# A change to a kernel

A Trainium2 kernel in raw Bass. Each change is traced through the code before it is run; then its result is given, and at the end why.

## The inputs

From the reference program:

~~~python
D_MODEL = 1024
BATCH = 1
SEQ = 256
DEPTH = 2
D_MIX = D_MODEL
D_FF = 2816
NORM_EPS = 1e-6
CONV_W = 4
A_WIDTH = 384
A_HEADS = 6
A_HEAD_DIM = A_WIDTH // A_HEADS
LRU_C = 8.0
B_WIDTH = 384
B_HEADS = 6
B_HEAD_DIM = B_WIDTH // B_HEADS
B_GROUPS = 2
B_STATE = 128
B_CHUNK = 128
B_CONV_DIM = B_WIDTH + 2 * B_GROUPS * B_STATE
B_IN = B_WIDTH + B_CONV_DIM + B_HEADS
C_WIDTH = 256
C_GROUPS = 4
C_GROUP_DIM = C_WIDTH // C_GROUPS
C_CHUNK = 128
IN_COLS = 2 * A_WIDTH + B_IN + 2 * C_WIDTH
RET_HEADS = 4
RET_QK_DIM = 128
RET_V_DIM = 128
RET_CHUNK = 128
MLA_HEADS = 8
MLA_NOPE = 64
MLA_ROPE = 32
MLA_V = 64
Q_LORA = 256
KV_LORA = 128
Q_BLOCK = 128
ROPE_THETA = 10000.0
EPS = 1e-6
RET_Q_W = RET_HEADS * RET_QK_DIM
RET_V_W = RET_HEADS * RET_V_DIM
IN_SPLITS = [RET_Q_W, RET_Q_W, RET_V_W, RET_V_W, Q_LORA, KV_LORA, MLA_ROPE]
IN_WIDTH = sum(IN_SPLITS)
IN_OFFSETS = list(np.cumsum(IN_SPLITS)[:-1])
MIX_WIDTH = RET_HEADS * RET_V_DIM + MLA_HEADS * MLA_V
def setup_inputs(seed=0):
    out = dict(first_inputs(seed))
    for name, value in second_inputs(seed + 1).items():
        if name != "x":
            out[name + "_2"] = value
    return out
def setup_inputs(seed=0):
    import zlib
    import numpy as np
    out = dict(_drawn_inputs(seed))
    spreads = {}
    factors = {'lru_b_r': 8.0,
     'lru_b_i': 8.0,
     'sgu_ln_g': 3.407,
     'sgu_ln_b': 8.0,
     'ffn1_norm_2': 8.0,
     'mix_norm_2': 4.255,
     'ret_head_norm_2': 8.0,
     'q_lat_norm_2': 8.0,
     'kv_lat_norm_2': 8.0,
     'qn_nope_2': 8.0,
     'qn_rope_2': 8.0,
     'kn_nope_2': 8.0,
     'kn_rope_2': 8.0,
     'ffn2_norm_2': 8.0}
    for name, (base, spread) in spreads.items():
        noise = np.random.default_rng([zlib.crc32(name.encode()), seed]).standard_normal(out[name].shape)
        drawn = base * np.exp(spread * noise) if base else spread * noise
        out[name] = __import__('jax').numpy.asarray(drawn.astype(out[name].dtype))
    for name, factor in factors.items():
        out[name] = (out[name] * factor).astype(out[name].dtype)
    return out
~~~

## The kernel

This version passes the check below. Parts that the changes do not touch are left out, as marked.

~~~python
import numpy as np
import concourse.bass as bass
import concourse.mybir as mybir
from concourse.alu_op_type import AluOpType as ALU
F32 = mybir.dt.float32
F32R = mybir.dt.float32r
I32 = mybir.dt.int32
ACT = mybir.ActivationFunctionType
AX = mybir.AxisListType
P = 128
T = 256
D = 1024
# ... lines 13 to 24 left out
STAGES = [("ffn", 0), ("mix1", 0), ("ffn", 1), ("ffn", 2), ("mix1", 1), ("ffn", 3),
          ("ffn", 4), ("mix2", 0), ("ffn", 5), ("ffn", 6), ("mix2", 1), ("ffn", 7)]
FFN_STAGE = [e for e, (k, _) in enumerate(STAGES) if k == "ffn"]
# ... lines 28 to 30 left out
UNITS_OF = {"ffn": FFN_UNITS, "mix1": MIX1_UNITS, "mix2": MIX2_UNITS}
FIRST_UNIT = [sum(UNITS_OF[k] for k, _ in STAGES[:e]) for e in range(len(STAGES) + 1)]
# ... lines 33 to 40 left out
def unit_gains():
    out = [None] * UNITS
    for e in FFN_STAGE:
        for j in range(CHUNKS):
            for q in range(4):
                out[FIRST_UNIT[e] + 6 * j + q] = (e, 2 * q)
# ... lines 47 to 52 stand in the diff
        if kind == "ffn":
            out += [1024] * FFN_UNITS
        elif kind == "mix1":
            out += [2 * ZDT_W] * 4 + [1024] * 25
        else:
            out += [2 * LAT_W] * 4 + [1024] * 4 + [UQ_W] * 2 + [1024] * 21
    return out
def columns(spec):
    at, out = 0, {}
# ... lines 62 to 73 left out
CONST, CONST_COLS = columns([
    ("ident", 128), ("upper", 128), ("later", 128), ("mask", 256), ("decay", 512),
    ("decay2", 512), ("inv", 80)])
def constants():
    c = np.zeros((P, CONST_COLS), np.float32)
    def put(name, a):
        at, n = CONST[name]
        c[:, at:at + n] = np.asarray(a, np.float32).reshape(P, n)
    i = np.arange(P)
    put("ident", np.eye(P))
# ... lines 84 to 100 left out
    def up(self):
        self.raised += 1
        return self.sem, 1
    def at(self, n):
        return self.sem, n
class Steps:
    def __init__(self, nc, name, table, first):
        self.sem, self.name, self.table, self.first, self.raised = (
            nc.alloc_semaphore(name), name, table, first, 0)
# ... lines 110 to 113 left out
    def at(self, step, turn):
        return self.sem, 1 if self.first else self.table[self.name, step, turn]
class Signals:
    def __init__(self, nc, table, first):
# ... lines 118 to 146 left out
        self.x_ready = [Signal(nc, f"x_ready_{t}") for t in two]
# ... lines 148 to 150 left out
        self.xn_ready = [Signal(nc, f"x_normed_{t}") for t in two]
        self.x_turned = [Signal(nc, f"x_turned_{t}") for t in two]
        self.x_high = [Signal(nc, f"x_high_{t}") for t in two]
        self.x_split = [Signal(nc, f"x_split_{t}") for t in two]
        self.pe = Steps(nc, "mixer_tensor", table, first)
        self.act = Steps(nc, "mixer_scalar", table, first)
        self.vec = Steps(nc, "mixer_vector", table, first)
        self.pool = Steps(nc, "mixer_gpsimd", table, first)
        self.freed = {}
class Memory:
    def __init__(self, nc):
# ... lines 162 to 164 left out
        self.xh, self.xl = sb("xh", [P, KD, T], F32R), sb("xl", [P, KD, T], F32R)
# ... lines 166 to 170 left out
        self.gpre = sb("gpre", [P, len(STAGES), KD])
# ... lines 172 to 178 left out
        self.cols = 17392
        self.scratch = sb("scratch", [P, self.cols])
        self.place = 0
        bank = [nc.alloc_psum_tensor(f"ps_{n}", [P, 512], F32)
                for n in ("acc00", "acc01", "acc10", "acc11", "gu0", "gu1", "tr0", "tr1")]
        self.acc = [[bank[0], bank[1]], [bank[2], bank[3]]]
        self.gu, self.tr = bank[4:6], bank[6:8]
# ... lines 186 to 194 left out
    def carve(self, at, *shape):
        n = int(np.prod(shape))
        assert at + n <= self.cols, (at, shape)
# ... lines 198 to 207 left out
        at, n = CONST[name]
        return self.const[:, at:at + n]
    def p1(self, name):
        at, n = P1[name]
        return self.params[:, at:at + n]
    def p2(self, name):
        at, n = P2[name]
# ... lines 215 to 246 left out
class Mixer2:
    def __init__(self, m):
        self.gg = m.carve(0, 2, 512)
        self.turn = m.carve(0, 2, 512)
        at = m.place
# ... lines 252 to 270 left out
        self.small = m.carve(m.cols - 240, 240)
        def cut(at, n):
            return self.small[:, at:at + n]
        assert end <= m.cols - 240, end
# ... lines 275 to 279 left out
        self.sum = cut(124, 16).rearrange("p (t n) -> p t n", t=2)
# ... lines 281 to 284 left out
        self.kr = m.carve(m.cols - 240 + 174, 2, 32)
        self.cT_h = m.fr[:, 0:768].rearrange("p (k t) -> p k t", k=3)
        self.cT_l = m.fr[:, 768:1536].rearrange("p (k t) -> p k t", k=3)
def tok(t):
    return slice(t * P, (t + 1) * P)
# ... lines 290 to 295 left out
def by_head(a, n):
    return a.rearrange("p (h d) -> p h d", h=n)
# ... lines 298 to 301 left out
def tensor_program(nc, m, s, m1, m2):
    pe = nc.tensor
    ident = m.C("ident")
    def split_weights(u, lo, n):
        slot = u % RING
        return m.wh[:, slot, lo:lo + n], m.wl[:, slot, lo:lo + n]
    def product(out, xh, xl, weights, start, stop):
        wh, wl = weights
        pe.matmul(out, xh, wh, start=start, stop=False)
        pe.matmul(out, xh, wl, start=False, stop=False)
        return pe.matmul(out, xl, wh, start=False, stop=stop)
# ... lines 313 to 338 stand in the diff
            k = 2 * q + kk
            p = product(m.gu[t][:, :], m.xh[:, k, tok(t)], m.xl[:, k, tok(t)],
                        split_weights(u, 512 * kk, 512), k == 0, k == KD - 1)
        if q == 3:
            p.then_inc(*s.gu_done[t].up())
            if t == 1:
                s.freed[u] = s.gu_done[t].at(s.gu_done[t].raised)
        elif t == 1:
            release(p, u, s.unit_free)
    def turn_hidden(f, j, t):
        pe.wait_ge(*s.hid_done[t].at(11 * f + j + 1))
        for i in range(2):
            p = pe.transpose(m.tr[t][:, i * P:(i + 1) * P], m.hid[:, t, i * P:(i + 1) * P], ident)
        p.then_inc(*s.turned[t].up())
    def down(f, j, t, half):
        place = hidden_place(j, t)
        pe.wait_ge(*s.hid_low[t].at(11 * f + j + 1))
        for i in range(2):
# ... lines 357 to 359 left out
            p = product(m.acc[t][half][:, :], m.hh[:, place, tok(i)], m.hl[:, place, tok(i)],
                        split_weights(u, 512 * half, 512), j == 0 and i == 0, j == LAST and i == 1)
            if j == LAST and i == 1:
                p.then_inc(*s.acc_done[t].up())
                s.freed[u] = s.acc_done[t].at(s.acc_done[t].raised)
            elif t == 1 and half == 1:
# ... lines 366 to 373 stand in the diff
            p = product(out[:, 0:width], m.xh[:, k, tok(t)], m.xl[:, k, tok(t)],
                        split_weights(u, kk * width, width), k == 0, k == KD - 1)
        if q == 3:
            p.then_inc(*s.pe.done(*step))
            if t == 1:
                s.freed[u] = s.pe.at(*step)
        elif t == 1:
            release(p, u, s.unit_free)
    def out_part(e, t, u, n, xh, xl):
        if t == 0:
            pe.wait_ge(*s.low_done.at(u + 1))
        for half in range(2):
            p = product(m.acc[t][half][:, :], xh, xl, split_weights(u, 512 * half, 512), n == 0,
# ... lines 387 to 392 left out
    def begin():
        turn_x(0, 0, 0)
        turn_x(0, 0, 1)
        turn_x(0, 1, 0)
# ... lines 397 to 400 left out
        turn_x(0, 1, 1)
# ... lines 402 to 424 left out
    def post(f, e):
# ... lines 426 to 439 left out
        turn_x(e, 0, 0)
        turn_x(e, 0, 1)
# ... lines 442 to 447 left out
        turn_x(e, 1, 0)
        gate_up(f + 1, 0, 0, 3)
        turn_x(e, 1, 1)
# ... lines 451 to 457 left out
    def plain(f, e):
# ... lines 459 to 473 left out
        turn_x(e, 0, 0)
        down(f, LAST, 1, 0)
        down(f, LAST, 1, 1)
        turn_x(e, 1, 0)
        turn_x(e, 0, 1)
        gate_up(f + 1, 0, 0, 0)
        turn_x(e, 1, 1)
# ... lines 481 to 508 left out
    def mix1(f, e):
        l = mixer_turn(e)
# ... lines 511 to 514 left out
        def tile(n, out):
# ... lines 516 to 518 left out
            for k in range(KD):
                w = slice(k * P, (k + 1) * P)
                pe.matmul(out, wh[:, w], m.xh[:, k, :], start=k == 0, stop=False)
                pe.matmul(out, wh[:, w], m.xl[:, k, :], start=False, stop=False)
                p = pe.matmul(out, wl[:, w], m.xh[:, k, :], start=False, stop=k == KD - 1)
            p.then_inc(*done(f"tile{n}", l))
            s.freed[u] = s.pe.at(f"tile{n}", l)
        def turn_three(source, bank, step):
            for j in range(3):
                p = pe.transpose(bank[:, j * P:(j + 1) * P], source(j), ident)
            p.then_inc(*done(step, l))
        def spatial(t):
            pe.wait_ge(*G.at("w_s", l))
            pe.wait_ge(*G.at(f"vn{t}", l))
            for g in range(4):
                p = pe.matmul(m.tr[t][:, 64 * g:64 * g + 64], m.p1("w_s")[:, g * P:(g + 1) * P],
                              m1.vu[:, t, 64 * g:64 * g + 64], start=True, stop=True)
            p.then_inc(*done(f"mixed{t}", l))
        def turn_spatial(t):
            pe.wait_ge(*V.at(f"sg{t}", l))
            for j in range(2):
                p = pe.transpose(m.tr[t][:, T + j * P:T + (j + 1) * P], m1.sg[:, t, j * P:(j + 1) * P], ident)
            p.then_inc(*done(f"sg turned{t}", l))
        def decay_sums():
# ... lines 543 to 546 left out
            for h in range(6):
                bank = (m.acc[0][0], m.acc[0][1], m.acc[1][0])[h // 2]
                for c in range(2):
                    at = T * (h % 2) + P * c
                    p = pe.matmul(bank[:, at:at + P], m1.ad[:, 6 * c + h:6 * c + h + 1].broadcast_to([P, P]),
                                  m.C("upper"), start=True, stop=True)
            p.then_inc(*done("heads", l))
        def lru_gates():
# ... lines 555 to 558 left out
            for n in range(6):
                w = m.p1(("w_r", "w_i")[n // 3])[:, (n % 3) * P:(n % 3 + 1) * P]
                bank = (m.acc[0][0], m.acc[0][1], m.acc[1][0])[n // 2]
                p = pe.matmul(bank[:, T * (n % 2):T * (n % 2) + T], w, conv[:, n % 3, :], start=True,
                              stop=True)
            p.then_inc(*done("lru gates", l))
        def chunk_scores():
# ... lines 566 to 568 left out
            for g in range(2):
                for c in range(2):
                    pe.matmul(m.tr[0][:, (2 * g + c) * P:(2 * g + c + 1) * P], conv[:, 3 + g, tok(c)],
                              conv[:, 5 + g, tok(c)], start=True, stop=True)
            for g in range(2):
                p = pe.transpose(m.tr[1][:, tok(g)], conv[:, 3 + g, 0:P], ident)
            p.then_inc(*done("cb", l))
        def turn_inputs(t):
            pe.wait_ge(*A.at("silu x", l))
            turn_three(lambda j: conv[:, 7 + j, tok(t)], m.gu[t], f"x turned{t}")
        def chunk_state():
            pe.wait_ge(*G.at("xdec", l))
            pe.wait_ge(*A.at("b_tok", l))
            for g in range(2):
                p = pe.matmul(m.tr[1][:, 192 * g:192 * g + 192], m1.b_tok[:, tok(g)],
                              m1.xdec[:, 192 * g:192 * g + 192], start=True, stop=True)
            p.then_inc(*done("state", l))
        def chunk_outputs(t):
# ... lines 587 to 589 left out
            for h in range(6):
                p = pe.matmul(m.gu[t][:, 64 * h:64 * h + 64], m1.diff[:, h, tok(t)],
                              m1.xdt[:, t, 64 * h:64 * h + 64], start=True, stop=True)
            p.then_inc(*done(f"y{t}", l))
        def from_state():
            pe.wait_ge(*A.at("state", l))
            pe.wait_ge(*V.at("cb", l))
            for g in range(2):
                p = pe.matmul(m.tr[0][:, 192 * g:192 * g + 192], conv[:, 5 + g, P:T],
                              m1.state[:, 192 * g:192 * g + 192], start=True, stop=True)
            p.then_inc(*done("y_off", l))
        def turn_normed(t):
            pe.wait_ge(*V.at(f"yn{t}", l))
            turn_three(lambda j: m1.y[:, t, j * P:(j + 1) * P], (m.tr[1], m.gu[0])[t], f"yn turned{t}")
        def zdt_part(t, q):
            part(e, t, zdt, q, ZDT_W, m.gu[t], True, (f"zdt{t}", l))
        def vu_part(t, q):
            part(e, t, vu, q, 512, m.tr[t], False, (f"vu{t}", l))
# ... lines 608 to 613 left out
        def output(t, n):
# ... lines 615 to 622 left out
            if k < 3:
                out_part(e, t, out + n, n, m.xh[:, k, tok(t)], m.xl[:, k, tok(t)])
            else:
                out_part(e, t, out + n, n, m1.mix_h[:, k - 3, tok(t)], m1.mix_l[:, k - 3, tok(t)])
# ... lines 627 to 633 left out
        turn_hidden(f, LAST, 0)
        down(f, LAST - 1, 1, 1)
        down(f, LAST, 0, 0)
        down(f, LAST, 0, 1)
        gate_up(f, LAST, 1, 0)
        gate_up(f, LAST, 1, 1)
# ... lines 640 to 647 stand in the diff
        vu_part(0, 0)
        zdt_part(0, 1)
        zdt_part(0, 2)
        vu_part(0, 1)
        zdt_part(0, 3)
        vu_part(0, 2)
        turn_x(e, 1, 0)
        turn_x(e, 1, 1)
# ... lines 656 to 706 left out
        turn_x(e + 1, 0, 0)
        output(1, 6)
        turn_x(e + 1, 0, 1)
# ... lines 710 to 713 left out
        turn_x(e + 1, 1, 0)
        turn_x(e + 1, 1, 1)
# ... lines 716 to 723 left out
    def mix2(f, e):
        turn = mixer_turn(e)
# ... lines 726 to 746 left out
        def turn_latent(t):
            pe.wait_ge(*V.at(f"lat{t}", turn))
            for j in range(3):
                p = pe.transpose(m.tr[t][:, j * P:(j + 1) * P], m2.lat[:, t, j * P:(j + 1) * P], ident)
            p.then_inc(*done(f"lat turned{t}", turn))
        def up_queries(t, i):
# ... lines 753 to 758 left out
            xh, xl = m2.cT_h[:, i, tok(t)], m2.cT_l[:, i, tok(t)]
            product(m.acc[0][0][:, :], xh, xl, split_weights(uq + i, 0, 512), i == 0, i == 1)
            p = product(m.acc[0][1][:, 0:256], xh, xl, split_weights(uq + i, 512, 256), i == 0, i == 1)
# ... lines 762 to 765 left out
            elif t == 1:
                release(p, uq + i, s.unit_free)
        def up_keys(t):
# ... lines 769 to 772 left out
            xh, xl = m2.cT_h[:, 2, tok(t)], m2.cT_l[:, 2, tok(t)]
            product(m.acc[1][0][:, :], xh, xl, split_weights(uq + 2, 0, 512), True, True)
            p = product(m.acc[1][1][:, :], xh, xl, split_weights(uq + 2, 512, 512), True, True)
# ... lines 776 to 778 left out
        def turn_heads(t, source, banks, step):
            for h in range(8):
                p = pe.transpose(banks[h // 4][0:96, (h % 4) * P:(h % 4 + 1) * P],
                                 source[:, t, 96 * h:96 * h + 96], ident)
            p.then_inc(*done(step, turn))
        def turn_queries(t):
# ... lines 785 to 787 left out
            turn_heads(t, m2.q, m.acc[0] if t else m.tr, f"q turned{t}")
        def turn_keys(t):
            pe.wait_ge(*G.at(f"k{t}", turn))
            pe.wait_ge(*A.at("v1" if t else "qT0", turn))
            turn_heads(t, m2.k, m.acc[1] if t else m.tr, f"k turned{t}")
        def turn_four(source, bank, step):
            for j in range(4):
                p = pe.transpose(bank[:, j * P:(j + 1) * P], source[:, j * P:(j + 1) * P], ident)
            p.then_inc(*done(step, turn))
        def turn_rotary(t, which):
# ... lines 798 to 800 left out
            turn_four(m2.rkq[:, t, which, :], (m.acc[0] if t else m.tr)[which], f"{name} turned{t}")
        def scores(t, heads, banks, step):
            n = (t + 1) * P
            for i, h in enumerate(heads):
                at = i * n
                p = pe.matmul(banks[at // 512][:, at % 512:at % 512 + n], m2.q_t[0:96, h, tok(t)],
                              m2.k_t[0:96, h, 0:n], start=True, stop=True)
            p.then_inc(*done(step, turn))
        def scores_first():
# ... lines 810 to 812 left out
            scores(0, range(8), m.tr, "s0")
# ... lines 814 to 820 left out
        def turn_weights(t, part):
# ... lines 822 to 827 left out
            for h in range(8) if t == 0 else range(4 * part, 4 * part + 4):
                for c in range(t + 1):
                    p = pe.transpose(m.tr[i // 4][:, (i % 4) * P:(i % 4 + 1) * P], m2.s[t][:, h, tok(c)],
                                     ident)
                    i += 1
            p.then_inc(*done(f"p turned{t}{part}", turn))
        def values(t):
            pe.wait_ge(*A.at("pT11" if t else "pT0", turn))
            pe.wait_ge(*(A.at("g0", turn) if t else V.at("max10", turn)))
            bank = m.gu[0] if t else m.acc[1][0]
            for h in range(8):
                for c in range(t + 1):
                    p = pe.matmul(bank[:, 64 * h:64 * h + 64], m2.p_t[t][:, h, tok(c)],
                                  m2.v[:, c, 64 * h:64 * h + 64], start=c == 0, stop=c == t)
            p.then_inc(*done(f"o{t}", turn))
        def retain(t):
# ... lines 844 to 849 left out
            for c in range(t + 1):
                for h in range(4):
                    p = pe.matmul(banks[c][:, h * P:(h + 1) * P], m2.rk_t[:, h, tok(c)],
                                  m2.rq_t[:, h, tok(t)], start=True, stop=True)
            p.then_inc(*done(f"r{t}", turn))
        def retained(t):
# ... lines 856 to 859 left out
            bank = m.gu[1] if t else m.acc[1][1]
            for h in range(4):
                for c in range(t + 1):
                    p = pe.matmul(bank[:, h * P:(h + 1) * P], m2.sd[:, c + t, h * P:(h + 1) * P],
# ... lines 864 to 871 left out
        def output(t, n):
# ... lines 873 to 878 left out
            out_part(e, t, out + n, n, m.xh[:, k, tok(t)], m.xl[:, k, tok(t)])
# ... lines 880 to 890 left out
        gate_up(f, LAST, 1, 3)
        down(f, LAST, 0, 0)
        turn_hidden(f, LAST, 1)
        down(f, LAST, 0, 1)
        down(f, LAST, 1, 0)
# ... lines 896 to 901 stand in the diff
        turn_x(e, 1, 1)
        lat_part(0, 2)
        lat_part(0, 3)
        lat_part(1, 0)
        lat_part(1, 1)
# ... lines 907 to 983 left out
        turn_x(e + 1, 0, 0)
# ... lines 985 to 987 left out
        turn_x(e + 1, 0, 1)
# ... lines 989 to 992 left out
        turn_x(e + 1, 1, 0)
        turn_x(e + 1, 1, 1)
# ... lines 995 to 1009 left out
def scalar_program(nc, m, s, m1, m2, aps):
    act, go = nc.scalar, nc.scalar.activation
    widths, gains = unit_widths(), unit_gains()
    at_unit = [0]
    def split(n):
        for _ in range(n):
# ... lines 1016 to 1021 left out
            if gains[u]:
                e, k = gains[u]
                go(m.wh[:, u % RING, 0:512], m.raw[:, u % RAW, 0:512], ACT.Copy, scale=m.gpre[:, e, k:k + 1])
                a = go(m.wh[:, u % RING, 512:1024], m.raw[:, u % RAW, 512:1024], ACT.Copy,
                       scale=m.gpre[:, e, k + 1:k + 2])
            else:
                a = go(m.wh[:, u % RING, 0:widths[u]], m.raw[:, u % RAW, 0:widths[u]], ACT.Copy)
# ... lines 1029 to 1037 left out
        go(m.mg[:, t, 512 * half:512 * half + 512], m.acc[t][half][:, :], ACT.Square, scale=scale,
           accum_out=m.pss[:, t, half:half + 1]).then_inc(*s.post_squared[t].up())
    def x_squares(e, t, half):
        if e:
            act.wait_ge(*s.x_ready[t].at(2 * (e - 1) + half + 1))
        elif t:
# ... lines 1044 to 1052 stand in the diff
        if j == 0:
            act.wait_ge(*s.x_rms[t].at(FFN_STAGE[f] + 1))
        go(m.s[:, t, :], m.gu[t][:, 0:CW], ACT.Silu, scale=m.xr[:, t:t + 1]).then_inc(*s.silu_done[t].up())
    def hidden_high(f, j, t):
        act.wait_ge(*s.turned[t].at(11 * f + j + 1))
        go(m.hh[:, hidden_place(j, t), :], m.tr[t][:, 0:CW], ACT.Copy).then_inc(*s.hid_high[t].up())
    def load_gain(e):
        if e:
            act.wait_ge(*s.x_ready[1].at(2 * e))
        act.dma_start(m.gpost[:, :], aps["post_gains"][e]).then_inc(s.post_gain_loaded, 16)
    def load_params(e):
        kind, l = STAGES[e]
        name, n = ("params1", P1_COLS) if kind == "mix1" else ("params2", P2_COLS)
        act.dma_start(m.params[:, 0:n], aps[name][l]).then_inc(s.params_loaded, 16)
    def load_row(e):
        mixer = m1 if STAGES[e][0] == "mix1" else m2
        act.dma_start(mixer.row, aps["gain_rows"][mixer_turn(e)]).then_inc(s.row_loaded, 16)
    def begin():
        split(1)
        x_high(0, 0, 0)
# ... lines 1073 to 1077 left out
        x_high(0, 0, 1)
        x_high(0, 1, 0)
# ... lines 1080 to 1086 left out
        x_high(0, 1, 1)
# ... lines 1088 to 1113 left out
    def post(f, e):
# ... lines 1115 to 1126 left out
        x_high(e, 0, 0)
        x_squares(e, 0, 0)
        hidden_high(f, LAST, 1)
        x_high(e, 0, 1)
# ... lines 1131 to 1137 left out
        x_high(e, 1, 0)
        x_high(e, 1, 1)
# ... lines 1140 to 1146 left out
    def plain(f, e):
# ... lines 1148 to 1159 left out
        x_high(e, 0, 0)
# ... lines 1161 to 1164 left out
        x_high(e, 1, 0)
        x_high(e, 1, 1)
        x_high(e, 0, 1)
# ... lines 1168 to 1183 left out
    def mix1(f, e):
        l = mixer_turn(e)
# ... lines 1186 to 1189 left out
        def gelu_vu(t):
            act.wait_ge(*E.at(f"vu{t}", l))
            go(m1.vu[:, t, :], m.tr[t][:, :], ACT.Gelu_apprx_tanh).then_inc(*done(f"vu{t}", l))
# ... lines 1193 to 1214 left out
        def decay_steps(g):
            act.wait_ge(*V.at("cs", l))
            act.wait_ge(*E.at("heads", l))
            for h in range(2 * g, 2 * g + 2):
                bank = (m.acc[0][0], m.acc[0][1], m.acc[1][0])[h // 2]
                for c in range(2):
                    at = T * (h % 2) + P * c
                    a = go(m1.diff[:, h, tok(c)], bank[:, at:at + P], ACT.Relu, scale=-1.0,
# ... lines 1223 to 1228 left out
        def sg_high(t):
            act.wait_ge(*E.at(f"sg turned{t}", l))
            go(m1.mix_h[:, 3:5, tok(t)], by_head(m.tr[t][:, T:2 * T], 2), ACT.Copy).then_inc(
                *done(f"sg high{t}", l))
        def sigmoids():
            act.wait_ge(*E.at("lru gates", l))
            for n in range(6):
                out = (m1.r, m1.i)[n // 3][:, n % 3, :]
                bank = (m.acc[0][0], m.acc[0][1], m.acc[1][0])[n // 2]
                a = go(out, bank[:, T * (n % 2):T * (n % 2) + T], ACT.Sigmoid,
# ... lines 1239 to 1261 left out
        def yn_high(t):
            act.wait_ge(*E.at(f"yn turned{t}", l))
            go(m1.mix_h[:, 0:3, tok(t)], by_head((m.tr[1], m.gu[0])[t][:, 0:384], 3),
               ACT.Copy).then_inc(*done(f"yn high{t}", l))
# ... lines 1266 to 1273 left out
        def b_out():
            act.wait_ge(*E.at("cb", l))
            go(m1.b_tok, m.tr[1][:, 0:T], ACT.Copy).then_inc(*done("b_tok", l))
        def state_out():
            act.wait_ge(*E.at("state", l))
            go(m1.state, m.tr[1][:, 0:384], ACT.Copy).then_inc(*done("state", l))
        def lru_high():
            act.wait_ge(*s.pool.at("lru out", l))
            act.wait_ge(*E.at("tile12", l))
            go(m.xh[:, 0:3, :], m1.r, ACT.Copy).then_inc(*done("lru high", l))
# ... lines 1284 to 1290 left out
        post_squares(e, 0, 0)
        split(1)
        post_squares(e, 0, 1)
        x_squares(e, 0, 0)
        x_squares(e, 0, 1)
# ... lines 1296 to 1308 stand in the diff
        split(1)
        silu_z(0)
        table(GELU)
        x_high(e, 1, 0)
        split(1)
        split(1)
        x_high(e, 1, 1)
# ... lines 1316 to 1386 left out
        x_high(e + 1, 0, 0)
        split(1)
        x_high(e + 1, 0, 1)
# ... lines 1390 to 1395 left out
        x_high(e + 1, 1, 0)
        x_squares(e + 1, 1, 1)
        x_high(e + 1, 1, 1)
# ... lines 1399 to 1405 left out
    def mix2(f, e):
        turn = mixer_turn(e)
# ... lines 1408 to 1414 left out
        def latent_high(t):
            act.wait_ge(*E.at(f"lat turned{t}", turn))
            for i in range(3):
                a = go(m2.cT_h[:, i, tok(t)], m.tr[t][:, i * P:(i + 1) * P], ACT.Copy,
                       scale=m.p2("lat")[:, i:i + 1])
            a.then_inc(*done(f"lat high{t}", turn))
        def rotary_out(t, which):
            name = ("rk", "rq")[which]
            act.wait_ge(*E.at(f"{name}{t}", turn))
            go(m2.rkq[:, t, which, :], m.gu[t][:, :], ACT.Copy).then_inc(*done(f"{name}{t}", turn))
# ... lines 1425 to 1430 left out
        def value_out(t):
            act.wait_ge(*E.at(f"up{t}", turn))
            go(m2.v[:, t, :], m.acc[1][1][:, :], ACT.Copy).then_inc(*done(f"v{t}", turn))
# ... lines 1434 to 1438 left out
        def heads_out(t, banks, out, scale, wait, step):
            act.wait_ge(*E.at(wait, turn))
            for i in range(2):
                src = banks[i][0:96, :].rearrange("p (h t) -> p h t", h=4)
                a = go(out[0:96, 4 * i:4 * i + 4, tok(t)], src, ACT.Copy, **scale)
            a.then_inc(*done(step, turn))
        def queries_out(t):
            act.wait_ge(*V.at("gqk", turn))
            heads_out(t, m.acc[0] if t else m.tr, m2.q_t, {"scale": m2.gqk[0:96, 0:1]}, f"q turned{t}",
                      f"qT{t}")
        def keys_out(t):
            heads_out(t, m.acc[1] if t else m.tr, m2.k_t, {}, f"k turned{t}", f"kT{t}")
        def weights(t, part):
            act.wait_ge(*V.at(f"max{t}{part}", turn))
            n = (t + 1) * P
            for h in range(8) if t == 0 else range(4 * part, 4 * part + 4):
                a = go(m2.s[t][:, h, 0:n], m2.s[t][:, h, 0:n], ACT.Exp, bias=m2.mx[:, t, h:h + 1],
                       accum_out=m2.sum[:, t, h:h + 1])
            a.then_inc(*done(f"p1{part}" if t else "p0", turn))
        def weights_out(t, part):
            act.wait_ge(*E.at(f"p turned{t}{part}", turn))
            n = 4 // (t + 1)
            for i, bank in enumerate(m.tr):
                h = 4 * part + i * n
                a = go(m2.p_t[t][:, h:h + n, :], bank[:, :].rearrange("p (h t) -> p h t", h=n), ACT.Copy)
            a.then_inc(*done(f"pT1{part}" if t else "pT0", turn))
        def rotary_turned(t, which):
            name = ("rk", "rq")[which]
            act.wait_ge(*E.at(f"{name} turned{t}", turn))
            go((m2.rk_t, m2.rq_t)[which][:, :, tok(t)], by_head((m.acc[0] if t else m.tr)[which][:, :], 4),
               ACT.Copy).then_inc(*done(f"{name}T{t}", turn))
        def retention_values(t):
            act.wait_ge(*E.at(f"rv{t}", turn))
            go(m2.rv[:, t, :], m.gu[t][:, :], ACT.Copy).then_inc(*done(f"rv{t}", turn))
# ... lines 1473 to 1476 left out
        def attended_high(t):
            act.wait_ge(*E.at(f"o turned{t}", turn))
            act.wait_ge(*E.at(f"rg{t}", turn))
            go(m.xh[:, 4:8, tok(t)], by_head((m.gu[0] if t else m.acc[1][0])[:, :], 4), ACT.Copy).then_inc(
                *done(f"o high{t}", turn))
        def retained_high(t):
            act.wait_ge(*E.at(f"y turned{t}", turn))
            act.wait_ge(*E.at(f"rg{t}", turn))
            go(m.xh[:, 0:4, tok(t)], by_head((m.gu[1] if t else m.acc[1][1])[:, :], 4), ACT.Copy).then_inc(
# ... lines 1486 to 1500 left out
        split(1)
        silu(f, LAST, 1)
        table(EXP)
        hidden_high(f, LAST, 1)
        x_squares(e, 0, 0)
# ... lines 1506 to 1513 stand in the diff
        x_high(e, 1, 1)
        split(1)
        latent_squares(0)
        latent_squares(1)
        split(1)
# ... lines 1519 to 1579 left out
        x_high(e + 1, 0, 0)
# ... lines 1581 to 1583 left out
        x_high(e + 1, 0, 1)
# ... lines 1585 to 1589 left out
        x_high(e + 1, 1, 0)
        split(1)
        x_high(e + 1, 1, 1)
# ... lines 1593 to 1609 left out
def vector_program(nc, m, s, m1, m2):
    vec = nc.vector
    tt, ts, stt = vec.tensor_tensor, vec.tensor_scalar, vec.scalar_tensor_tensor
    widths, gains = unit_widths(), unit_gains()
    at_unit = [0]
    def split(n):
        for _ in range(n):
# ... lines 1617 to 1621 left out
            if gains[u]:
                e, k = gains[u]
                stt(m.wl[:, u % RING, 0:512], m.raw[:, u % RAW, 0:512], m.gpre[:, e, k:k + 1],
                    m.wh[:, u % RING, 0:512].bitcast(F32), ALU.mult, ALU.subtract)
                v = stt(m.wl[:, u % RING, 512:1024], m.raw[:, u % RAW, 512:1024], m.gpre[:, e, k + 1:k + 2],
                        m.wh[:, u % RING, 512:1024].bitcast(F32), ALU.mult, ALU.subtract)
            else:
                v = tt(m.wl[:, u % RING, 0:w], m.raw[:, u % RAW, 0:w], m.wh[:, u % RING, 0:w].bitcast(F32),
                       ALU.subtract)
            v.then_inc(*s.low_done.up())
            at_unit[0] += 1
    def post_scale(e, t, half):
        vec.wait_ge(s.post_gain_loaded, 16 * e)
        vec.wait_ge(*s.post_squared[t].at(2 * (e - 1) + half + 1))
        cols = slice(512 * half, 512 * half + 512)
        tt(m.mg[:, t, cols], m.acc[t][half][:, :], m.gpost[:, cols], ALU.mult).then_inc(
# ... lines 1638 to 1642 left out
    def post_add(e, t, half):
        vec.wait_ge(*s.post_rms[t].at(e))
        vec.wait_ge(*s.post_scaled[t].at(2 * (e - 1) + half + 1))
        cols = slice(512 * half, 512 * half + 512)
        stt(m.x[:, t, cols], m.mg[:, t, cols], m.pr[:, t:t + 1], m.x[:, t, cols], ALU.mult,
            ALU.add).then_inc(*s.x_ready[t].up())
    def update(e, t, half):
        cols = slice(512 * half, 512 * half + 512)
        vec.wait_ge(*s.acc_done[t].at(2 * (e - 1) + half + 1))
        stt(m.x[:, t, cols], m.acc[t][half][:, :], ADD_SCALE[e], m.x[:, t, cols], ALU.mult,
            ALU.add).then_inc(*s.x_ready[t].up())
    def x_mean(e, t):
# ... lines 1655 to 1672 stand in the diff
            ALU.mult).then_inc(*s.hid_done[t].up())
    def hidden_low(f, j, t):
        vec.wait_ge(*s.hid_high[t].at(11 * f + j + 1))
        place = hidden_place(j, t)
        tt(m.hl[:, place, :], m.tr[t][:, 0:CW], m.hh[:, place, :].bitcast(F32), ALU.subtract).then_inc(
            *s.hid_low[t].up())
    def begin():
        x_low(0, 0, 0)
# ... lines 1681 to 1684 left out
        x_low(0, 1, 0)
        x_low(0, 0, 1)
# ... lines 1687 to 1692 left out
        x_low(0, 1, 1)
# ... lines 1694 to 1710 left out
    def post(f, e):
# ... lines 1712 to 1725 left out
        x_low(e, 0, 0)
# ... lines 1727 to 1729 left out
        x_low(e, 0, 1)
# ... lines 1731 to 1737 left out
        x_low(e, 1, 0)
        split(1)
        x_mean(e, 1)
        x_low(e, 1, 1)
# ... lines 1742 to 1747 left out
    def plain(f, e):
# ... lines 1749 to 1762 left out
        x_low(e, 0, 0)
# ... lines 1764 to 1766 left out
        x_low(e, 1, 0)
        split(1)
        x_low(e, 1, 1)
        x_low(e, 0, 1)
# ... lines 1771 to 1790 left out
    def mix1(f, e):
        l = mixer_turn(e)
# ... lines 1793 to 1799 left out
        def conv(n):
            taps, _, j, c = conv_params(n)
# ... lines 1802 to 1811 left out
        def softplus_one():
# ... lines 1813 to 1815 left out
            stt(sp[1], sp[2], -1.0, sp[1], ALU.add, ALU.subtract).then_inc(*done("sp lost", l))
        def softplus_sum():
# ... lines 1818 to 1822 left out
            tt(sp[3], sp[3], sp[1], ALU.subtract).then_inc(*done("sp log", l))
# ... lines 1824 to 1845 left out
        def lru_low():
            vec.wait_ge(*A.at("lru high", l))
            tt(m.xl[:, 0:3, :], m1.r, m.xh[:, 0:3, :].bitcast(F32), ALU.subtract).then_inc(
                *done("lru low", l))
        def masked_scores():
            vec.wait_ge(*E.at("cb", l))
            tt(m1.cb.rearrange("p g (c l) -> p (g c) l", c=2), by_head(m.tr[0][:, :], 4),
               each(m.C("upper"), 4), ALU.mult).then_inc(*done("cb", l))
        def x_steps(t):
            vec.wait_ge(*E.at(f"x turned{t}", l))
            x = by_head(m.gu[t][:, 0:384], 6)
            tt(by_head(m1.xdt[:, t, :], 6), x, spread(sp[4][:, 6 * t:6 * t + 6], 64), ALU.mult).then_inc(
                *done(f"xdt{t}", l))
        def x_skips(t):
            vec.wait_ge(*E.at(f"x turned{t}", l))
            x = by_head(m.gu[t][:, 0:384], 6)
            tt(by_head(m1.xd[:, t, :], 6), x, spread(m.p1("ssd_d"), 64), ALU.mult).then_inc(
                *done(f"xd{t}", l))
        def y_from_state():
# ... lines 1865 to 1867 left out
            tt(by_head(m1.xdec, 6), by_head(m.tr[0][:, 0:384], 6), spread(m1.ecs, 64),
# ... lines 1869 to 1871 left out
            tt(m1.xd[:, 1, :], m1.xd[:, 1, :], m1.xdec, ALU.add).then_inc(*done("xd sum", l))
        def y_out(t):
            vec.wait_ge(*own("xd sum" if t else "xd0", l))
# ... lines 1875 to 1884 left out
        def yn_low(t):
            vec.wait_ge(*A.at(f"yn high{t}", l))
            tt(m1.mix_l[:, 0:3, tok(t)], by_head((m.tr[1], m.gu[0])[t][:, 0:384], 3),
               m1.mix_h[:, 0:3, tok(t)].bitcast(F32), ALU.subtract).then_inc(*done(f"yn low{t}", l))
# ... lines 1889 to 1895 left out
        def v_norm(t):
            vec.wait_ge(*G.at(f"rstd{t}", l))
            ts(m1.vu[:, t, 0:256], m1.vu[:, t, 0:256], m1.mv[:, t, 0:1], m1.rstd[:, t, 1:2], ALU.subtract,
               ALU.mult).then_inc(*done(f"vn{t}", l))
        def gated(t):
            vec.wait_ge(*E.at(f"mixed{t}", l))
            for g in range(4):
                c = slice(64 * g, 64 * g + 64)
                v = stt(m1.sg[:, t, c], m.tr[t][:, c], m.p1("b_s")[:, g:g + 1],
                        m1.vu[:, t, 256 + 64 * g:256 + 64 * g + 64], ALU.add, ALU.mult)
            v.then_inc(*done(f"sg{t}", l))
        def sg_low(t):
            vec.wait_ge(*A.at(f"sg high{t}", l))
            tt(m1.mix_l[:, 3:5, tok(t)], by_head(m.tr[t][:, T:2 * T], 2),
               m1.mix_h[:, 3:5, tok(t)].bitcast(F32), ALU.subtract).then_inc(*done(f"sg low{t}", l))
# ... lines 1911 to 1920 left out
        post_mean(e, 0)
        post_scale(e, 0, 1)
        post_add(e, 0, 0)
        post_add(e, 0, 1)
        split(1)
# ... lines 1926 to 1933 stand in the diff
        split(1)
        split(1)
# ... lines 1936 to 1942 stand in the diff
        x_mean(e, 1)
        normed(e, 1, 0)
        normed(e, 1, 1)
        split(1)
        x_low(e, 1, 0)
        x_low(e, 1, 1)
# ... lines 1949 to 2016 left out
        x_low(e + 1, 0, 0)
        split(1)
        split(1)
        x_low(e + 1, 0, 1)
# ... lines 2021 to 2027 left out
        x_low(e + 1, 1, 0)
        x_mean(e + 1, 1)
        x_low(e + 1, 1, 1)
# ... lines 2031 to 2038 left out
    def mix2(f, e):
        turn = mixer_turn(e)
# ... lines 2041 to 2053 left out
        def latent_low(t):
            vec.wait_ge(*A.at(f"lat high{t}", turn))
            for i in range(3):
                v = stt(m2.cT_l[:, i, tok(t)], m.tr[t][:, i * P:(i + 1) * P], m.p2("lat")[:, i:i + 1],
                        m2.cT_h[:, i, tok(t)].bitcast(F32), ALU.mult, ALU.subtract)
            v.then_inc(*done(f"lat low{t}", turn))
        def head_means(t):
            ss = m2.ss[:, t, :]
            vec.wait_ge(*A.at(f"up squared{t}", turn))
            vec.tensor_reduce(ss[:, 0:8], by_head(m2.q[:, t, 0:512], 8), AX.X, ALU.add)
            vec.tensor_reduce(ss[:, 8:16], by_head(m2.k[:, t, 0:512], 8), AX.X, ALU.add)
            vec.tensor_reduce(ss[:, 16:24], by_head(m2.q[:, t, 512:768], 8), AX.X, ALU.add).then_inc(
# ... lines 2066 to 2070 left out
        def heads(t):
            mr = m2.mr[:, t, :]
            q, k = by_head(m2.q[:, t, :], 8), by_head(m2.k[:, t, :], 8)
# ... lines 2074 to 2076 left out
            tt(q[:, :, 0:64], by_head(m.acc[0][0][:, :], 8), spread(mr[:, 0:8], 64), ALU.mult)
            tt(k[:, :, 0:64], by_head(m.acc[1][0][:, :], 8), spread(mr[:, 8:16], 64), ALU.mult)
            x = by_head(m2.tmp[:, 0:256], 8)
            tt(x, by_head(m.acc[0][1][:, 0:256], 8), spread(mr[:, 16:24], 32), ALU.mult).then_inc(
# ... lines 2081 to 2083 left out
        def query_rope(t):
            q, x, turned = by_head(m2.q[:, t, :], 8), by_head(m2.tmp[:, 0:256], 8), by_head(
# ... lines 2086 to 2106 left out
        def masked(t, part):
# ... lines 2108 to 2111 left out
            for i, bank in enumerate(m.acc[1 - part] if t else m.tr):
                h = 4 * part + i * per
                v = stt(m2.s[t][:, h:h + per, 0:n], bank[:, :].rearrange("p (h n) -> p h n", h=per), scale,
                        each(mask, per), ALU.mult, ALU.add)
            v.then_inc(*done(f"scores{t}{part}", turn))
        def largest(t, part):
            n = (t + 1) * P
            lo, hi = (4 * part, 4 * part + 4) if t else (0, 8)
            vec.wait_ge(*own(f"scores{t}{part}", turn))
            vec.tensor_reduce(m2.mx[:, t, lo:hi], m2.s[t][:, lo:hi, 0:n], AX.X, ALU.max).then_inc(
                *done(f"top{t}{part}", turn))
            vec.wait_ge(*own(f"top{t}{part}", turn))
            ts(m2.mx[:, t, lo:hi], m2.mx[:, t, lo:hi], -1.0, None, ALU.mult).then_inc(
                *done(f"max{t}{part}", turn))
        def attended(t):
            for step in ("p10", "p11") if t else ("p0",):
                vec.wait_ge(*A.at(step, turn))
            vec.reciprocal(m2.rs[:, t, :], m2.sum[:, t, :]).then_inc(*done(f"rs{t}", turn))
            vec.wait_ge(*own(f"rs{t}", turn))
            vec.wait_ge(*E.at(f"o{t}", turn))
            tt(by_head(m2.o[:, t, :], 8), by_head((m.gu[0] if t else m.acc[1][0])[:, :], 8),
# ... lines 2133 to 2137 left out
        def mix_low(k, t, bank, wait, step):
            vec.wait_ge(*A.at(wait, turn))
            tt(m.xl[:, k:k + 4, tok(t)], by_head(bank[:, :], 4), m.xh[:, k:k + 4, tok(t)].bitcast(F32),
               ALU.subtract).then_inc(*done(step, turn))
        def decayed(t):
            vec.wait_ge(*E.at(f"r{t}", turn))
            for c, bank in enumerate(m.acc[0] if t else [m.acc[1][1]]):
                v = tt(m2.sd[:, c + t, :], bank[:, :], m.C("decay" if c == t else "decay2"), ALU.mult)
            v.then_inc(*done(f"sd{t}", turn))
        def retained_means(t):
            vec.wait_ge(*A.at(f"y squared{t}", turn))
            vec.tensor_reduce(m2.rss[:, t, :], by_head(m2.y[:, t, :], 4), AX.X, ALU.add).then_inc(
# ... lines 2150 to 2153 left out
        def retained(t):
            bank = m.gu[1] if t else m.acc[1][1]
            vec.wait_ge(*G.at(f"y rms{t}", turn))
            vec.wait_ge(*G.at(f"gg{t}", turn))
            for h in range(4):
                c = slice(h * P, (h + 1) * P)
                v = stt(m2.y[:, t, c], bank[:, c], m2.rr[:, t, h:h + 1], m2.gg[:, t, c], ALU.mult, ALU.mult)
# ... lines 2161 to 2174 left out
        split(1)
        update(e, 0, 0)
        hidden_low(f, LAST, 1)
        update(e, 0, 1)
        x_mean(e, 0)
# ... lines 2180 to 2191 stand in the diff
        latent_means(0)
        split(1)
        latents(0)
        split(1)
        split(1)
# ... lines 2197 to 2255 left out
        x_low(e + 1, 0, 0)
# ... lines 2257 to 2261 left out
        x_low(e + 1, 0, 1)
        split(1)
        x_low(e + 1, 1, 0)
        x_low(e + 1, 1, 1)
# ... lines 2266 to 2277 left out
def gpsimd_program(nc, m, s, m1, m2, aps):
    pool = nc.gpsimd
    tt, ts = pool.tensor_tensor, pool.tensor_scalar
# ... lines 2281 to 2341 left out
    def mix1(f, e):
        l = mixer_turn(e)
        done, A, V = s.pool.done, s.act, s.vec
        def spatial_mask():
            tt(by_head(m.p1("w_s"), 4), by_head(m.p1("w_s"), 4), each(m.C("upper"), 4), ALU.mult).then_inc(
# ... lines 2347 to 2375 left out
        def decayed_scores():
            pool.wait_ge(*V.at("cb", l))
            pool.wait_ge(*A.at("decays", l))
            for g in range(2):
                hs = slice(3 * g, 3 * g + 3)
                a = tt(m1.diff[:, hs, :], m1.diff[:, hs, :], each(m1.cb[:, g, :], 3), ALU.mult)
            a.then_inc(*done("decayed", l))
        def to_state():
            pool.wait_ge(*V.at("xdt0", l))
            pool.wait_ge(*A.at("dec", l))
            tt(by_head(m1.xdec, 6), by_head(m1.xdt[:, 0, :], 6), spread(m1.dec, 64), ALU.mult).then_inc(
# ... lines 2387 to 2408 left out
    def mix2(f, e):
# ... lines 2410 to 2446 left out
        def keys(t):
            pool.wait_ge(*V.at(f"kr{t}", turn))
            pool.tensor_copy(by_head(m2.k[:, t, :], 8)[:, :, 64:96], each(m2.kr[:, t, :], 8)).then_inc(
# ... lines 2450 to 2478 left out
def sync_program(nc, m, s, aps):
# ... lines 2480 to 2492 left out
    for t in range(2):
        for half in range(2):
            cols = slice(512 * half, 512 * half + 512)
            sp.wait_ge(*s.x_ready[t].at(2 * (len(STAGES) - 1) + half + 1))
            sp.dma_start(aps["out"][:, t, cols], m.x[:, t, cols]).then_inc(s.stored, 16)
# ... lines 2498 to 2512 left out
def weight_stream(a):
    out = np.zeros((UNITS, P, 1024), np.float32)
    at = [0]
# ... lines 2516 to 2519 left out
    def ffn(w_gate, w_up, w_down):
# ... lines 2521 to 2592 left out
        for name, source in (("ssd_norm", "ssd_norm_g"), ("ssd_d", "ssd_d"), ("dt_bias", "ssd_dt_bias"),
                             ("a_log", "ssd_a_log"), ("ln_g", "sgu_ln_g"), ("ln_b", "sgu_ln_b")):
# ... lines 2595 to 2630 left out
    for first in (True, False):
# ... lines 2632 to 2642 left out
~~~

## The check

Each version is built for the chip and then run in the instruction-level simulator with its race detector on. The run must end, and the outputs must be finite and agree with the reference within bounds. A version can fail by a data race, a semaphore race, a deadlock, NaN or inf, wrong values, a read of memory that it has not written, or a refusal by the build. The simulator fills memory that was never written with NaN and refuses most reads of bytes that still belong to an earlier tile.

## Change 1, to the kernel above

~~~diff
--- before.py
+++ after.py
@@ -47,6 +47,20 @@
     return out
 def mixer_turn(e):
     return sum(k != "ffn" for k, _ in STAGES[:e])
+def pieces(e, t):
+    if STAGES[e][0] != "ffn" and t == 0:
+        return (0, 2), (2, 4), (4, 8)
+    return (0, 4), (4, 8)
+def piece_count(e, t, i):
+    return sum(len(pieces(n, t)) for n in range(e)) + i + 1
+def normed_count(e, t, i):
+    return sum(len(pieces(n, t)) for n in range(e) if STAGES[n][0] != "ffn") + i + 1
+def piece_of(e, t, q):
+    return [lo for lo, _ in pieces(e, t)].index(2 * q) if 2 * q in [lo for lo, _ in pieces(e, t)] else None
+def turned_at(m, e, t, n):
+    lo, hi = pieces(e, t)[n]
+    bank = m.tr[0] if lo == 2 else m.acc[t][lo // 4]
+    return bank[:, 0:(hi - lo) * P]
 def unit_widths():
     out = []
     for kind, _ in STAGES:
@@ -313,26 +327,26 @@
     def release(instruction, u, signal):
         instruction.then_inc(*signal.up())
         s.freed[u] = signal.at(signal.raised)
-    def turn_x(e, t, half):
+    def turn_x(e, t, n):
         kind = STAGES[e][0]
+        lo, hi = pieces(e, t)[n]
         if kind != "ffn":
-            pe.wait_ge(*s.xn_ready[t].at(2 * mixer_turn(e) + half + 1))
+            pe.wait_ge(*s.xn_ready[t].at(normed_count(e, t, n)))
         elif e:
-            pe.wait_ge(*s.x_ready[t].at(2 * (e - 1) + half + 1))
-        elif t and half == 0:
+            pe.wait_ge(*s.x_ready[t].at(2 * (e - 1) + n + 1))
+        elif t and n == 0:
             pe.wait_ge(s.x_b_loaded, 16)
         source = m.x if kind == "ffn" else m.mg
-        for i in range(4):
-            k = 4 * half + i
-            p = pe.transpose(m.acc[t][half][:, i * P:(i + 1) * P], source[:, t, k * P:(k + 1) * P], ident)
+        for k in range(lo, hi):
+            p = pe.transpose(turned_at(m, e, t, n)[:, (k - lo) * P:(k - lo + 1) * P], source[:, t, k * P:(k + 1) * P], ident)
         p.then_inc(*s.x_turned[t].up())
     def gate_up(f, j, t, q):
         e = FFN_STAGE[f]
         u = FIRST_UNIT[e] + 6 * j + q
         if q == 0 and 11 * f + j:
             pe.wait_ge(*s.hid_done[t].at(11 * f + j))
-        if j == 0 and q % 2 == 0:
-            pe.wait_ge(*s.x_split[t].at(2 * e + q // 2 + 1))
+        if j == 0 and piece_of(e, t, q) is not None:
+            pe.wait_ge(*s.x_split[t].at(piece_count(e, t, piece_of(e, t, q))))
         if t == 0 or j in (0, LAST):
             pe.wait_ge(*s.low_done.at(u + 1))
         for kk in range(2):
@@ -366,8 +380,8 @@
                 release(p, u, s.unit_free)
     def part(e, t, u0, q, width, out, first, step=None):
         u = u0 + q
-        if first and q % 2 == 0:
-            pe.wait_ge(*s.x_split[t].at(2 * e + q // 2 + 1))
+        if first and piece_of(e, t, q) is not None:
+            pe.wait_ge(*s.x_split[t].at(piece_count(e, t, piece_of(e, t, q))))
         pe.wait_ge(*s.low_done.at(u + 1))
         for kk in range(2):
             k = 2 * q + kk
@@ -640,8 +654,9 @@
         gate_up(f, LAST, 1, 2)
         gate_up(f, LAST, 1, 3)
         turn_x(e, 0, 0)
+        turn_x(e, 0, 1)
         turn_hidden(f, LAST, 1)
-        turn_x(e, 0, 1)
+        turn_x(e, 0, 2)
         zdt_part(0, 0)
         down(f, LAST, 1, 0)
         down(f, LAST, 1, 1)
@@ -896,6 +911,7 @@
         down(f, LAST, 1, 1)
         turn_x(e, 0, 0)
         turn_x(e, 0, 1)
+        turn_x(e, 0, 2)
         lat_part(0, 0)
         lat_part(0, 1)
         turn_x(e, 1, 0)
@@ -1044,9 +1060,10 @@
             act.wait_ge(s.x_b_loaded, 16)
         go(m.mg[:, t, 512 * half:512 * half + 512], m.x[:, t, 512 * half:512 * half + 512], ACT.Square,
            scale=1 / 32, accum_out=m.xss[:, t, half:half + 1]).then_inc(*s.x_squared[t].up())
-    def x_high(e, t, half):
-        act.wait_ge(*s.x_turned[t].at(2 * e + half + 1))
-        go(m.xh[:, 4 * half:4 * half + 4, tok(t)], by_head(m.acc[t][half][:, :], 4), ACT.Copy).then_inc(
+    def x_high(e, t, n):
+        lo, hi = pieces(e, t)[n]
+        act.wait_ge(*s.x_turned[t].at(piece_count(e, t, n)))
+        go(m.xh[:, lo:hi, tok(t)], by_head(turned_at(m, e, t, n), hi - lo), ACT.Copy).then_inc(
             *s.x_high[t].up())
     def silu(f, j, t):
         act.wait_ge(*s.gu_done[t].at(11 * f + j + 1))
@@ -1296,13 +1313,14 @@
         split(1)
         silu(f, LAST, 1)
         x_high(e, 0, 0)
+        x_high(e, 0, 1)
         hidden_high(f, LAST, 1)
         split(1)
         split(1)
         split(1)
         post_squares(e, 1, 0)
         post_squares(e, 1, 1)
-        x_high(e, 0, 1)
+        x_high(e, 0, 2)
         split(1)
         x_squares(e, 1, 0)
         x_squares(e, 1, 1)
@@ -1506,8 +1524,9 @@
         x_squares(e, 0, 1)
         x_squares(e, 1, 0)
         x_high(e, 0, 0)
+        x_high(e, 0, 1)
         x_squares(e, 1, 1)
-        x_high(e, 0, 1)
+        x_high(e, 0, 2)
         split(1)
         split(1)
         x_high(e, 1, 0)
@@ -1655,18 +1674,19 @@
         vec.wait_ge(*s.x_squared[t].at(2 * e + 2))
         ts(m.xm[:, t:t + 1], m.xss[:, t, 0:1], m.xss[:, t, 1:2], EPS, ALU.add, ALU.add).then_inc(
             *s.x_mean[t].up())
-    def normed(e, t, half):
+    def normed(e, t, n):
+        lo, hi = pieces(e, t)[n]
         vec.wait_ge(*s.x_rms[t].at(e + 1))
         vec.wait_ge(s.row_loaded, 16 * (mixer_turn(e) + 1))
         row = (m1 if STAGES[e][0] == "mix1" else m2).row
-        cols = slice(512 * half, 512 * half + 512)
+        cols = slice(lo * P, hi * P)
         stt(m.mg[:, t, cols], m.x[:, t, cols], m.xr[:, t:t + 1], row[:, cols], ALU.mult, ALU.mult).then_inc(
             *s.xn_ready[t].up())
-    def x_low(e, t, half):
-        vec.wait_ge(*s.x_high[t].at(2 * e + half + 1))
-        k = slice(4 * half, 4 * half + 4)
-        tt(m.xl[:, k, tok(t)], by_head(m.acc[t][half][:, :], 4), m.xh[:, k, tok(t)].bitcast(F32),
-           ALU.subtract).then_inc(*s.x_split[t].up())
+    def x_low(e, t, n):
+        lo, hi = pieces(e, t)[n]
+        vec.wait_ge(*s.x_high[t].at(piece_count(e, t, n)))
+        tt(m.xl[:, lo:hi, tok(t)], by_head(turned_at(m, e, t, n), hi - lo),
+           m.xh[:, lo:hi, tok(t)].bitcast(F32), ALU.subtract).then_inc(*s.x_split[t].up())
     def hidden(f, j, t):
         vec.wait_ge(*s.silu_done[t].at(11 * f + j + 1))
         stt(m.hid[:, t, :], m.gu[t][:, CW:2 * CW], m.xr[:, t:t + 1], m.s[:, t, :], ALU.mult,
@@ -1926,8 +1946,10 @@
         x_mean(e, 0)
         normed(e, 0, 0)
         normed(e, 0, 1)
+        normed(e, 0, 2)
         hidden(f, LAST, 1)
         x_low(e, 0, 0)
+        x_low(e, 0, 1)
         hidden_low(f, LAST, 1)
         split(1)
         split(1)
@@ -1936,7 +1958,7 @@
         post_scale(e, 1, 0)
         post_mean(e, 1)
         post_scale(e, 1, 1)
-        x_low(e, 0, 1)
+        x_low(e, 0, 2)
         post_add(e, 1, 0)
         post_add(e, 1, 1)
         split(1)
@@ -2180,12 +2202,14 @@
         update(e, 1, 0)
         normed(e, 0, 0)
         normed(e, 0, 1)
+        normed(e, 0, 2)
         update(e, 1, 1)
         x_low(e, 0, 0)
+        x_low(e, 0, 1)
         x_mean(e, 1)
         normed(e, 1, 0)
         normed(e, 1, 1)
-        x_low(e, 0, 1)
+        x_low(e, 0, 2)
         x_low(e, 1, 0)
         split(1)
         x_low(e, 1, 1)
~~~

### Trace

1. The diff, in order.
- `pieces`: token tile 0 of a mixer stage becomes (0,2),(2,4),(4,8); everything else stays (0,4),(4,8). `piece_count`, `normed_count` and `piece_of` turn pieces into semaphore values. `turned_at` picks the PSUM bank: `m.tr[0]` for `lo == 2`, else `m.acc[t][lo // 4]`.
- `turn_x`: waits `xn_ready` at `normed_count`, transposes `lo..hi`, raises `x_turned`.
- `gate_up`, `part`: `x_split` waits by piece.
- Tensor order, mix1 and mix2: a third `turn_x` for tile 0.
- `x_high`, and the scalar order in both mixers: three pieces.
- `normed`, `x_low`, and the vector order in both mixers: three pieces.

2. Counters. `STAGES` starts ffn, mix1, ffn, ffn, mix1. For tile 0 the pieces per stage are 2,3,2,2,3. `piece_count(0,0,i)` gives 1,2. `piece_count(1,0,i)` gives 3,4,5. `piece_count(2,0,i)` gives 6,7. For e=4 the sum is 9, so 10,11,12. The last stage, e=11, has 8 ffn and 4 mixer stages overall; before it stand 7 ffn and 4 mixers, 14+12=26, so 27,28. The printed bodies raise `x_turned[0]`, `x_high[0]` and `x_split[0]` once per piece, three times in a mixer and twice in an ffn stage. Tile 1 gives 2e+i+1, as before. `normed_count(1,0,i)` is 1,2,3; for e=4 it is 4,5,6; three `normed` calls match. Tile 1 gives 2 per mixer.

3. `turn_x` for ffn stages keeps `x_ready[t].at(2 * (e - 1) + n + 1)` with n in 0,1. Every `turn_x(e + 1, ...)` after a mixer is an ffn stage, because each mixer is followed by ffn in `STAGES`. No call with n=2 falls on a two-piece stage, and the printed calls with n=2 are all tile 0 of a mixer.

4. `piece_of`. Mixer tile 0: q=0→0, q=1→1, q=2→2, q=3→None (6 is no start). Tile 1 and ffn: q=0→0, q=2→1, odd→None. A part with q covers k=2q, 2q+1, so q=1 reads k=2,3 and now waits piece 1; q=3 reads k=6,7, covered by piece 2. `vu_part` has `first` False; `vu_part(0,1)` reads k=2,3 after `zdt_part(0,1)` has waited on the same queue. `vu_part(0,2)` follows `zdt_part(0,2)`. Reads are covered.

5. Shapes. Piece 1 yields `m.tr[0][:, 0:256]`, and `by_head(..., 2)` gives [128,2,128], matching `xh[:, 2:4, tok(0)]`. Piece 0 uses 256 columns of acc00; piece 2 all 512 of acc01. The transposes write exactly what is read, so no unwritten column enters. Engines stay legal: PE writes PSUM, ScalarE and VectorE read it, with one PSUM input each.

6. Does piece 1 overwrite tr0 while the hidden transposes are still being read? `turn_hidden(f, LAST, 0)` wrote it; readers are `hidden_high` and then `hidden_low`. In mix1 `down(f, LAST, 0, 0)` waits `hid_low[0]` at 11f+LAST+1 and is queued before `turn_x(e, 0, 1)`. In mix2 the same `down` precedes too. `hidden_low` itself waits `hid_high`. Both readers are finished. `turn_hidden(f, LAST, 1)` uses tr1.

7. Is tr0 overwritten before piece 1 is read? In mix1 the PE order is `turn_x` 0,1; `turn_hidden`; `turn_x` 2; `zdt_part(0, 0)`; `down(f, LAST, 1, 0)`; `down(f, LAST, 1, 1)`; then `vu_part(0, 0)` into `m.tr[0]`. The last comes before `zdt_part(0, 1)`, the only part that waits on piece 1, and `vu_part` waits only `low_done`. A suspected write-after-read. But `down(f, LAST, 1, 0)` waits `hid_low[1]` at 11f+LAST+1. That increment sits on `hidden_low(f, LAST, 1)`, queued on VectorE after `x_low(e, 0, 1)`. The Trainium skill states that VectorE's queue is strict FIFO and that the next op does not start until the pipe empties, except for ops not held; a later instruction's completion thus follows the earlier reads of PSUM, and `hidden_low` reads PSUM from the same quadrant 0 as `x_low`, and both write quadrant 0 of SBUF. `x_low(e, 0, 1)` itself waited for `x_high(e, 0, 1)`. So both readers are behind that wait.

8. tr0 in mix2: the three `turn_x` come first, then `lat_part(0, 0)` and `lat_part(0, 1)`; the latter is presumably through `part` with `first` true, and waits for piece 1. The bank of `lat_part` is in left-out lines. The printed `rotary_out` and `retention_values` read `m.gu[t]`, and `turn_latent` writes `m.tr[0]` only after `V.at("lat0")`, later than the parts. If the lat parts used tr0, part 0 would meet piece 1 unordered; nothing printed shows that.

9. acc banks. `turn_x(e, 0, 0)` writes acc00 after `normed`, which follows `post_scale`/`post_add` (mix1) or `update` (mix2) on VectorE. The scalar squares of acc00 come before `post_mean`. Piece 2 writes acc01 after the third `normed`, behind both halves. These orders hold.

10. xh/xl overwrite: `x_high(e, 0, 1)` writes k=2,3 of tile 0. The preceding ffn's `gate_up(f, LAST, ...)` readers are earlier on PE than the transposes it waits for. `mg`: `normed` runs after `x_rms` at e+1, behind both squares that write `mg`.

11. Deadlock, mix1. VectorE: three `normed`, `hidden`, `x_low` 0, `x_low` 1, `hidden_low`. ScalarE: `silu`, `x_high` 0, `x_high` 1, `hidden_high`. PE: `turn_x` 0, 1, `turn_hidden`, `turn_x` 2. `turn_x` 1 needs only `normed` 1; `x_high` 1 needs only that; `turn_hidden` needs `hidden`, queued before any `x_low`; `hidden` needs `silu`. `x_high` 2 sits after `post_squares(e, 1, 1)`, whose `down` needs only piece 0 and `hidden_low`. No cycle.

12. Deadlock, mix2. `x_high` 0 and 1 precede `x_squares(e, 1, 1)`, which needs `update(e, 1, 1)`; that stands before `x_low` 0 on VectorE. `x_mean(e, 1)` comes after `x_low` 1 and needs squares behind `x_high` 1 only. `x_low` 2 follows and needs `x_high` 2, whose transposes are already queued ahead of the lat parts. `turn_x(e, 1, 0)` needs `normed(e, 1, 0)`, before `x_low` 2. It closes.

13. Forecast. Counts, shapes and orders agree. The riskiest access is `vu_part(0, 0)` overwriting tr0, closed by `pe.wait_ge(*s.hid_low[t].at(11 * f + j + 1))` in `down`. What remains is the unprinted bank of the lat parts and any unprinted `x_split` wait. A pass is expected.

Verdict before the run: it passes the check (chance of passing: 86 in 100).

### Result

The version passed the check.

## Why change 1 passed

A near version failed with a data race:

~~~text
PsumBankConflict: PSUM bank conflict (core 0): Activation READ(ps_acc00) and the earlier PE WRITE(ps_acc00) both use PSUM bank 0, partitions 0-31, and nothing orders them: the earlier instruction is PE instruction #842 and engine Activation is only synchronized with PE instructions through #840.
Prior Instruction I-1059 :  PE Matmult out=[dt.float32@ps_acc00_set+384:[[512, 128], [1, 128]]] in=[dt.float32@sb_const_set:[[1744, 128], [1, 128]], dt.float32@sb_scratch_set+384:[[17392, 128], [1, 128]]] start_tensor_calc=True stop_tensor_calc=True is_transpose=True tile_size=(128, 128) tile_position=(0, 0)  update:S[x_turned_0]++1
[cut]
~~~

From that version to this one:

~~~diff
--- before.py
+++ after.py
@@ -58,4 +58,8 @@
 def piece_of(e, t, q):
     return [lo for lo, _ in pieces(e, t)].index(2 * q) if 2 * q in [lo for lo, _ in pieces(e, t)] else None
+def turned_at(m, e, t, n):
+    lo, hi = pieces(e, t)[n]
+    bank = m.tr[0] if lo == 2 else m.acc[t][lo // 4]
+    return bank[:, 0:(hi - lo) * P]
 def unit_widths():
     out = []
@@ -335,5 +339,5 @@
         source = m.x if kind == "ffn" else m.mg
         for k in range(lo, hi):
-            p = pe.transpose(m.acc[t][k // 4][:, k % 4 * P:(k % 4 + 1) * P], source[:, t, k * P:(k + 1) * P], ident)
+            p = pe.transpose(turned_at(m, e, t, n)[:, (k - lo) * P:(k - lo + 1) * P], source[:, t, k * P:(k + 1) * P], ident)
         p.then_inc(*s.x_turned[t].up())
     def gate_up(f, j, t, q):
@@ -1060,6 +1064,5 @@
         lo, hi = pieces(e, t)[n]
         act.wait_ge(*s.x_turned[t].at(piece_count(e, t, n)))
-        at = lo % 4 * P
-        go(m.xh[:, lo:hi, tok(t)], by_head(m.acc[t][lo // 4][:, at:at + (hi - lo) * P], hi - lo), ACT.Copy).then_inc(
+        go(m.xh[:, lo:hi, tok(t)], by_head(turned_at(m, e, t, n), hi - lo), ACT.Copy).then_inc(
             *s.x_high[t].up())
     def silu(f, j, t):
@@ -1683,6 +1686,5 @@
         lo, hi = pieces(e, t)[n]
         vec.wait_ge(*s.x_high[t].at(piece_count(e, t, n)))
-        at = lo % 4 * P
-        tt(m.xl[:, lo:hi, tok(t)], by_head(m.acc[t][lo // 4][:, at:at + (hi - lo) * P], hi - lo),
+        tt(m.xl[:, lo:hi, tok(t)], by_head(turned_at(m, e, t, n), hi - lo),
            m.xh[:, lo:hi, tok(t)].bitcast(F32), ALU.subtract).then_inc(*s.x_split[t].up())
     def hidden(f, j, t):
~~~

The most fragile point is token tile 0 of a mixer stage. `turn_x(e, 0, 1)` is queued straight after `turn_x(e, 0, 0)` and waits only on `xn_ready`. `x_high(e, 0, 0)` waits only on `x_turned` for piece 0. Nothing orders the ScalarE read of piece 0 against the PE write of piece 1.

The near version put both in `m.acc[t][k // 4]`, which is acc00, at columns `k % 4 * P`. Its message shows this: an Activation read of `ps_acc00` meets PE #842, a transpose to `ps_acc00` +384 (the k=3 slice) that raises `x_turned_0`, while Activation is synchronized through #840. Piece 1 is two transposes, so #840 is likely the last of piece 0; the reader is likely `x_high(e, 0, 0)`. Disjoint columns do not help: the PSUM page says engines collide per bank × quadrant, and the message says the same.

Here `bank = m.tr[0] if lo == 2 else m.acc[t][lo // 4]` gives piece 1 its own bank. In mix1, tr0 is free before it, since `down(f, LAST, 0, 0)` waits on `hid_low[0]`. It is read before `vu_part(0, 0)` rewrites it, since `down(f, LAST, 1, 0)` waits on `hid_low[1]`, raised after `x_low(e, 0, 1)` in VectorE's queue.

The trace in hindsight. The forecast was right. Step 7 decided tr0's reuse, but no step asked why pieces 0 and 1 must not share acc00.

Step 7 is false where "both write quadrant 0 of SBUF" supports completion order: in the VectorE page equal quadrants make an op not held, so it may start earlier. The FIFO order and the simulator pass remain; the chip is not run.

Step 11, "needs only piece 0 and hidden_low", is false: `zdt_part(0, 0)` also waits on `low_done`, and `turn_x(e, 0, 2)`, queued ahead, waits on `normed(e, 0, 2)`.

Step 12, "needs squares behind x_high 1 only", is false: `x_squares(e, 1, 0)` stands ahead of `x_high(e, 0, 0)`.

Step 8 rested on left-out lines for the lat parts' bank; the pass settles that doubt in the simulator only.

To carry over. When a PSUM transfer is split into pieces that PE may write while another engine reads an earlier piece, check that the pieces lie in different banks (or at least different quadrants), and that each borrowed bank's old and next users are ordered, here by a wait.
